# A change to a kernel

A Trainium2 kernel in raw Bass. Each change is traced through the code before it is run; then its result is given, and at the end why.

## The inputs

From the reference program:

~~~python
D_MODEL = 1024
BATCH = 1
SEQ = 512
DEPTH = 1
D_CONV = 1024
CONV_WIDTH = 31
RWKV_HEAD = 64
RWKV_HEADS = D_MODEL // RWKV_HEAD
D_RWKV = RWKV_HEADS * RWKV_HEAD
DECAY_LORA = 64
AAA_LORA = 64
TS_WIDTH = 3 * D_RWKV + DECAY_LORA + AAA_LORA
SPLITS = (D_CONV, 2 * D_CONV, 3 * D_CONV, 3 * D_CONV + TS_WIDTH, 3 * D_CONV + TS_WIDTH + D_RWKV, 3 * D_CONV + TS_WIDTH + D_RWKV + D_MODEL)
D_IN = 3 * D_CONV + TS_WIDTH + D_RWKV + 2 * D_MODEL
RWKV_SPLITS = (D_RWKV, 2 * D_RWKV, 3 * D_RWKV, 3 * D_RWKV + DECAY_LORA)
RMS_EPS = 1e-6
LN_EPS = 1e-5
GN_EPS = 64e-5
L2_EPS = 1e-12
DEPTH_2 = 2
CHUNK = 64
N_META = 16
Q_BLOCK = 128
N_A = max(1, DEPTH_2 // 2)
N_B = DEPTH_2 - N_A
N_HEADS = 8
A_HEAD_DIM = D_MODEL // N_HEADS
A_KV_HEADS = 2
IDX_HEADS = 8
IDX_DIM = 64
TOPK_MAX = 256
A_Q = N_HEADS * A_HEAD_DIM
A_KV = A_KV_HEADS * A_HEAD_DIM
A_IDXQ = IDX_HEADS * IDX_DIM
A_IN = A_Q + 2 * A_KV + A_IDXQ + IDX_DIM + IDX_HEADS
B_HEAD_DIM = D_MODEL // (2 * N_HEADS)
def setup_inputs(seed=0):
    out = dict(first_inputs(seed))
    for name, value in second_inputs(seed + 1).items():
        if name != "x":
            out[name + "_2"] = value
    return out
def setup_inputs(seed=0):
    import zlib
    import numpy as np
    out = dict(_drawn_inputs(seed))
    spreads = {}
    factors = {'ada_b': 3.27,
     'conv_b': 7.898,
     'conv_ln_b': 8.0,
     'rwkv_w2': 7.831,
     'rwkv_a0': 3.773,
     'rwkv_gn_b': 7.48,
     'qn_a_2': 5.697,
     'kn_a_2': 5.196,
     'lam_q1_2': 4.857,
     'lam_k1_2': 4.694,
     'lam_q2_2': 6.633,
     'conv_b_2': 4.414,
     'kn_b_2': 3.287,
     'qn_b_2': 3.739,
     'subln_b_2': 2.695}
    for name, (base, spread) in spreads.items():
        noise = np.random.default_rng([zlib.crc32(name.encode()), seed]).standard_normal(out[name].shape)
        drawn = base * np.exp(spread * noise) if base else spread * noise
        out[name] = __import__('jax').numpy.asarray(drawn.astype(out[name].dtype))
    for name, factor in factors.items():
        out[name] = (out[name] * factor).astype(out[name].dtype)
    return out
~~~

## The kernel

This version passes the check below. Parts that the changes do not touch are left out, as marked.

~~~python
from contextlib import ExitStack
from itertools import chain
import math
import numpy as np
import concourse.bass as bass
from concourse import mybir
F32 = mybir.dt.float32
F32R = mybir.dt.float32r
ALU = mybir.AluOpType
ACT = mybir.ActivationFunctionType
P = 128
S = 512
# ... lines 13 to 16 left out
DECAY = math.exp(-0.5)
NEG = -1.0e30
# ... lines 19 to 28 stand in the diff
          + 2 * "sgrgrdsgrgrdsgrdgrgg" + "sgrgrdsgrgrdgrgrgraag" + "grgragrgrgrgrgraagr" + 2 * "grgragrgrgrgrgraag"
          + "ga" + 3 * ("aaga" "aaga" "aagag") + 3 * "aaga" + 7 * "aagag" + 2 * "aaga" + 3 * ("aagag" "aaga" "aagag") + "aaga"
# ... lines 31 to 33 left out
VEC = {}
def _columns():
    at = 0
    for name, n in [("c", 8), ("ada_b", 24), ("norm_g", 8), ("conv_k", 31 * 8), ("conv_b", 8),
# ... lines 38 to 43 left out
        VEC[name] = at
        at += n
    VEC["end"] = at
_columns()
NV = VEC["end"]
CI, CONE, CBLK, CPAIR, CLEV = 0, 128, 256, 384, 512
# ... lines 50 to 52 left out
NC = CEPS + 8
EPS = (1e-6, 1e-5, 64e-5)
NG = 656
WIDTH = [144, 272, 400, 528]
# ... lines 57 to 65 stand in the diff
        for kp in range(4):
            units.append(("ada", g, kp, 8))
    for j in range(8):
        units.append(("w_in", 1024 + j * P, 0, 8))
# ... lines 70 to 85 stand in the diff
    for j in range(4):
        units.append(("a_in", 1536 + j * P, 0, 8))
    for j in range(2):
        units.append(("a_in", 1024 + j * P, 0, 8))
    for j in range(2):
        units.append(("a_in", 1280 + j * P, 0, 8))
    for j in range(8):
        units.append(("a_in", j * P, 0, 8))
    for k0 in range(0, 8, 2):
        for j in range(8):
            units.append(("a_out", j * P, k0, 2))
# ... lines 97 to 159 left out
    def up(self, step, *key):
        name = SIGNAL_OF[step]
        n = self.n[name] = self.n.get(name, 0) + 1
        assert not self.known or self.value[(step, *key)] == n, (step, key)
        assert self.known or (step, *key) not in self.value, (step, key)
        self.value[(step, *key)] = n
        return self.sems[name], 1
    def at(self, step, *key):
        assert not self.known or (step, *key) in self.value, (step, key)
        return self.sems[SIGNAL_OF[step]], self.value.get((step, *key), 1)
class Waits:
    def __init__(self, engine):
        self.engine, self.seen = engine, {}
    def wait_ge(self, sem, value):
        if self.seen.get(id(sem), 0) < value:
            self.seen[id(sem)] = value
            self.engine.wait_ge(sem, value)
# ... lines 177 to 179 left out
def build(nc, wall, xT, vecs, consts, onehot, relt, lora, metaT, outT, gdram, odram):
    ctx = ExitStack()
    with ctx:
        tally = Tally(lambda name: ctx.enter_context(nc.semaphore("s_" + name)))
        up, at = tally.up, tally.at
        base = 16512
        room = 229344
        def sb(name, off, cols, dt=F32, parts=P):
            assert base + off + cols * 4 <= room, (name, off + cols * 4)
            return nc.alloc_sbuf_tensor_at(name, [parts, cols], dt, offset=base + off)
        def grid(t, k):
            return t.rearrange("p (k n) -> p k n", k=k)
        PS = ctx.enter_context(nc.psum_tensor("PS", [P, 8, 512], F32))
        s_raw = [ctx.enter_context(nc.semaphore(f"s_raw{i}")) for i in range(NRAW)]
        s_c, s_x, s_tab, s_gd, s_lora, s_od, s_res, s_meta, s_tz, s_out = (
            ctx.enter_context(nc.semaphore(n)) for n in
            ("s_c", "s_x", "s_tab", "s_gd", "s_lora", "s_od", "s_res", "s_meta", "s_tz", "s_out"))
        s_ol = [ctx.enter_context(nc.semaphore(n)) for n in ("s_ol0", "s_ol1")]
# ... lines 198 to 205 left out
        vec = keep("vec", NV)
        con = keep("con", NC)
        mod = keep("mod", 24)
# ... lines 209 to 216 left out
        ident, ones, blk = cst(CI), cst(CONE), cst(CBLK)
        omu, ka1, kk256 = own[:, 0:25], own[:, 25:33], own[:, 33:41]
        hhi = grid(sb("hhi", top, 8 * S, F32R), 8)
        hlo = grid(sb("hlo", top + 16384, 8 * S, F32R), 8)
        u = grid(sb("u", top + 32768, 8 * 542), 8)
        uv = u[:, :, 30:542]
        z1 = top + 32768 + 8 * 542 * 4
# ... lines 224 to 253 left out
        Rp, oc, og_, sqo, os_ = (tmp(n, S) for n in ("Rp", "oc", "og_", "sqo", "os"))
# ... lines 255 to 262 left out
        Ph = grid(tmp("Ph", S), 8)
# ... lines 264 to 275 left out
        yhi = grid(sb("yhi", z1 + 4096, 8 * S, F32R), 8)
        ylo = grid(sb("ylo", z1 + 20480, 8 * S, F32R), 8)
        keep8 = grid(sb("keep8", z1 + 36864, 8 * S), 8)
        mm = grid(sb("mm", z1 + 53248, 8 * S), 8)
        t1b = grid(sb("t1b", z1 + 69632, 2 * S), 2)
# ... lines 281 to 287 stand in the diff
        Hx = H[:, :, 16:T]
        x2 = grid(sb("x2", z1 + 20480, 8 * S), 8)
        assert HOFF - 2 * 8 * T * 4 >= z1 + 53248
        sq3, acc3 = grid(sb("sq_f", z1 + 44672, 2 * S), 2), grid(sb("acc_f", z1 + 48768, 2 * S), 2)
        rstd3 = sb("rstd_f", z1 + 52864, S)
        sqm = grid(sb("sqm", z1 + 54912, 128), 8)
        NOFF = HOFF - 2 * 8 * T * 4
        m = [top]
        def blockmem(name, cols, dt=F32, parts=P):
            t = sb(name, m[0], cols, dt, parts)
# ... lines 298 to 347 left out
        def halves(n, b):
            if n <= 512:
                return [(PS[:, b, 0:n], 0, n)]
            return [(PS[:, b, 0:HT], 0, HT), (PS[:, b + 1, 0:HT], HT, HT)]
# ... lines 352 to 359 left out
        units = plan_units()
        NU = len(units)
        offs, slot, LO = [], [], []
        n = s = 0
        for what, _, _, nk in units:
# ... lines 365 to 371 left out
        ada_unit = {unit[1:3]: i for i, unit in enumerate(units) if unit[0] == "ada"}
# ... lines 373 to 390 left out
        def run(order, **parts):
            for name in order:
                next(parts[name], None)
            for part in parts.values():
                for _ in part:
                    pass
        shifts = [unit for j in range(-2, 9) for unit in fills(j) if unit[0] in ("low", "mix")]
        def nothing():
            return iter(())
# ... lines 400 to 408 left out
        def tensor(e):
            on = Waits(e)
            count = Count()
# ... lines 412 to 430 left out
            def full(*args, **kw):
                for _ in product(*args, **kw):
                    pass
# ... lines 434 to 480 left out
            free = {2: [("mod", 3)], 3: [("mrow", 2)], 4: [("gsb",)], 5: [("gsb",)]}
            left = {0: ("sg", 7), 1: ("u", 7)}
            def bank(key, *then):
                b = 2 + turns[0] % 4
                turns[0] += 1
                for step in free[b]:
                    on.wait_ge(*at(*step))
                free[b] = then
                banks[key] = b
                return b
            def fill(j):
                for kind, p, n in fills(j):
# ... lines 493 to 499 stand in the diff
                on.wait_ge(s_lora, 16)
                b = bank(("w", j), ("s_w", j))
                b2 = bank(("a", j), ("aa", j))
                on.wait_ge(*at("lw"))
                e.matmul(PS[:, b, :], lor[0:64, j * P:(j + 1) * P], lw[0:64, :], start=True, stop=True).then_inc(*up("lora_w", j))
                e.matmul(PS[:, b2, :], lor[64:128, j * P:(j + 1) * P], lw[64:128, :], start=True, stop=True).then_inc(*up("lora_a", j))
                yield
                b = bank(("kk", j), ("kk_max", j))
                on.wait_ge(*at("kk_sq", j))
                e.matmul(PS[:, b, :], blk, tB[:, :], start=True, stop=True).then_inc(*up("kk_sum", j))
                yield
                yield
                yield
                yield
            def core(j):
# ... lines 515 to 616 left out
            def side(j):
                on.wait_ge(*at("Rp", j))
                on.wait_ge(*at("Ph", j))
                for c in range(1, 8):
                    o = 64 * (c // 2)
                    on.wait_ge(*at("S", j, c - 1))
                    if c < 7:
                        for rows in rowsof:
                            e.matmul(PS[rows, 6 + c % 2, 256 + o:320 + o], Ph[rows, c, :], Sc[rows, (c - 1) % 2, :],
                                     start=False, stop=True, skip_group_check=True)
                    for rows in rowsof:
                        q = e.matmul(PS[rows, 6 + c % 2, o:o + 64], Sc[rows, (c - 1) % 2, :], Rp[rows, c * 64:c * 64 + 64],
                                     start=False, stop=True, skip_group_check=True)
                    q.then_inc(*up("O_sum", j, c))
                    yield
                yield
                b = bank(("gn_mean", j), ("gn_mean", j))
                on.wait_ge(*at("oc", j))
                e.matmul(PS[:, b, :], blk, oc[:, :], start=True, stop=True).then_inc(*up("oc_sum", j))
                yield
                b = bank(("gn_var", j), ("gn_log", j))
                on.wait_ge(*at("gn_sq", j))
                e.matmul(PS[:, b, :], blk, sqo[:, :], start=True, stop=True).then_inc(*up("gn_sum", j))
                yield
# ... lines 641 to 649 stand in the diff
                b = 4 + j % 2
                if j > 1:
                    on.wait_ge(*at("mm", j - 2))
                else:
# ... lines 654 to 682 stand in the diff
                full("conv_out", yhi, ylo, halves(S, b), (lambda k: on.wait_ge(*at("y2", k))) if j == 0 else None)
            for j in range(8):
# ... lines 685 to 692 stand in the diff
                for step in free2[b]:
                    on.wait_ge(*at(*step))
                free2[b] = then
                return b
            def bank_free(b, *then):
                for step in free2[b]:
                    on.wait_ge(*at(*step))
                free2[b] = then
# ... lines 701 to 704 left out
            def sums(src, n, b, mat):
# ... lines 706 to 804 left out
            def attend_a():
# ... lines 806 to 821 left out
                def turn(n):
                    h, i = steps[n]
                    q0, nq, w = rows_of(i)
                    L = La[:, n % 3, :]
# ... lines 826 to 901 left out
            def attend():
# ... lines 903 to 926 left out
                def turn(n):
                    h, i = steps[n]
                    q0, nq, w = rows_of(i)
                    L = Lb[:, 2 * (n % 3), :]
# ... lines 931 to 981 left out
        def scalar(e):
            on = Waits(e)
            count = Count()
# ... lines 985 to 989 left out
            def act(out, src, func, **kw):
                if func in (ACT.Ln, ACT.Exp):
                    log_exp()
                elif func in (ACT.Sigmoid, ACT.Silu, ACT.Tanh):
                    table[0] = func
                return e.activation(out, src, func, **kw)
# ... lines 996 to 1004 left out
            def passed():
                ahead(count.take() + 3)
# ... lines 1007 to 1010 left out
            def power(dst, n, b, scale, eps, log, rsqrt):
                log_exp()
                act(sv(dst[:, 0:n], n), psv(n, b), ACT.Ln, scale=scale, bias=epscol[eps]).then_inc(*up(*log))
                on.wait_ge(*at(*log))
                act(dst[:, 0:n], dst[:, 0:n], ACT.Exp, scale=-0.5).then_inc(*up(*rsqrt))
# ... lines 1016 to 1043 left out
            def fill(j):
                for kind, p, n in fills(j):
# ... lines 1046 to 1048 left out
                    src = PS[:, k % 2, :]
                    on.wait_ge(*at("unit", count.next - 1))
                    if kind in ("low", "mix"):
                        mu = 24 if kind == "low" else 8 * n + p
                        on.wait_ge(*at("shift_zero"))
                        q = shifts.index((kind, p, n))
                        if q == 2:
                            on.wait_ge(*at("low", 0, 0))
# ... lines 1057 to 1059 left out
                        act(zs[q % 2][:, 1:S + 1], src, ACT.Identity,
                            scale=col("rwkv_mu", mu)).then_inc(*up("shifted", kind, p, n))
                    elif kind == "rog":
# ... lines 1063 to 1068 stand in the diff
                            on.wait_ge(*at("bonus", 6))
                            on.wait_ge(*at("bv", 6))
# ... lines 1071 to 1074 left out
                        act(sg8[:, p, :], src, ACT.Sigmoid).then_inc(*up("gate_sg", p))
                    yield
            def prep(j):
# ... lines 1078 to 1082 left out
                on.wait_ge(*at("mix", j, 1))
                act(tB[:, :], kx[j % 2][:, :], ACT.Square, scale=kk256[:, j:j + 1]).then_inc(*up("kk_sq", j))
# ... lines 1085 to 1105 left out
            def core(j):
# ... lines 1107 to 1136 left out
                act(PQ[:, 4:8, :], by4(PS[:, banks["PQ", j, 1], :]), ACT.Copy, scale=-1.0).then_inc(*up("PQ_end", j))
# ... lines 1138 to 1140 left out
            def side(j):
                for _ in range(7):
                    yield
                on.wait_ge(*at("O_sum", j, 7))
                act(by_parity(oc[:, :]), two_banks((6, 7), 0), ACT.Copy).then_inc(*up("oc", j))
                yield
                on.wait_ge(*at("gn_mean", j))
                act(sqo[:, :], oc[:, :], ACT.Square).then_inc(*up("gn_sq", j))
                yield
                on.wait_ge(*at("gn_sum", j))
                power(sqo, S, banks["gn_var", j], 1.0 / 64, 64e-5, ("gn_log", j), ("gn_rs", j))
                yield
# ... lines 1153 to 1200 stand in the diff
                on.wait_ge(*at("mixed", j))
                if j == 0:
                    on.wait_ge(*at("unit", h_last))
                act(mhi[:, j, :], mm[:, j, :], ACT.Copy).then_inc(*up("m_hi", j))
            for j in range(8):
                passed()
                on.wait_ge(*at("x2", j))
                if j == 0:
                    on.wait_ge(*at("m", 7))
                act(Hx[:, j, :], x2[:, j, :], ACT.Copy, scale=col("final_g", j)).then_inc(*up("H0", j))
# ... lines 1211 to 1213 left out
                act(nhi[:, j, :], H[:, j, :], ACT.Copy, scale=col("ln_attn_g_2", j)).then_inc(*up("n0_hi", j))
# ... lines 1215 to 1420 left out
            def attend():
# ... lines 1422 to 1426 left out
                def scores(n):
# ... lines 1428 to 1430 left out
                    for s in range(2):
                        L = Lb[0:nq, 2 * (n % 3) + s, 0:w]
                        act(L, L, ACT.Exp, bias=cell(n, s, 1), accum_out=cell(n, s, 2)).then_inc(*up("b_exp", n, s))
                def weights(n):
                    h, i = steps[n]
                    q0, nq, w = rows_of(i)
                    L = Lb[0:nq, 2 * (n % 3), 0:w]
# ... lines 1438 to 1464 left out
                for n in range(N + 6):
# ... lines 1466 to 1480 left out
                    if n >= 10 and n % 5 == 0:
                        h = n // 5 - 2
                        on.wait_ge(*at("ob_f", h))
                        act(ohi_b[:, h, :], oTb[:, h % 3, :], ACT.Copy).then_inc(*up("ob_hi", h))
# ... lines 1485 to 1490 left out
            assert count.next == NU
        def vector(e):
            on = Waits(e)
            count = Count()
            gate_free = [False]
            def gate_step(i):
                g, kp = units[i][1:3]
                on.wait_ge(s_raw[i % NRAW], 16 * (i // NRAW + 1))
                for k in range(2):
# ... lines 1500 to 1511 stand in the diff
                    if units[i][0] == "ada":
                        gate_step(i)
                    elif LO[i] == "lo_dve":
                        w = slice(0, units[i][3] * P)
                        on.wait_ge(*at("hi", i))
                        e.tensor_tensor(wlo[slot[i]][:, w], raw[i % NRAW][:, w], whi[slot[i]][:, w].bitcast(F32),
                                        ALU.subtract).then_inc(*up("lo_dve", i))
            def passed():
                ahead(count.take() + 3)
                return count.next - 1
            def steps_of_product():
                for _ in range(7):
                    yield
                passed()
            def accumulate(k, src, dst, name, first_free=None):
                if k == 0:
                    e.tensor_copy(dst, src).then_inc(*up(name, k))
                else:
                    on.wait_ge(*at(name, k - 1))
                    e.tensor_tensor(dst, dst, src, ALU.add).then_inc(*up(name, k))
            def groups(g):
                for kp in range(4):
                    i = 4 * g + kp
                    on.wait_ge(s_raw[i % NRAW], 16 * (i // NRAW + 1))
                    for k in range(2):
                        sck = sc[:, 2 * kp + k:2 * kp + k + 1]
                        r = raw[i % NRAW][:, k * 512:(k + 1) * 512]
                        name = ("mod_part", g) if kp == 3 and k else ("ada_dve", i) if k else ("mod_half", i)
                        if kp == k == 0:
                            if g == 3:
                                on.wait_ge(*at("mod_sum", 1))
                            e.tensor_scalar(macc[:, :], r, sck, None, ALU.mult).then_inc(*up(*name))
                        else:
                            on.wait_ge(*(at("mod_half", i) if k else at("ada_dve", i - 1)))
# ... lines 1546 to 1552 stand in the diff
                accumulate(k, sq0[:, k % 2, :], acc0[:, :], "x_squares")
            on.wait_ge(*at("x_rstd"))
# ... lines 1555 to 1557 left out
            mod_end(0)
            mod_end(1)
            groups(3)
            mod_end(2)
            mod_end(3)
            count.next = count.done = 16
# ... lines 1564 to 1566 left out
            on.wait_ge(*at("mod", 3))
# ... lines 1568 to 1597 left out
            conv = convolution()
            def bg(n):
                for _ in range(n):
                    next(conv, None)
            def taps(n):
                for _ in range(n):
                    next(conv, None)
                    yield
# ... lines 1606 to 1617 left out
            def fill(j):
                for kind, p, n in fills(j):
                    yield from steps_of_product()
                    k = made[0]
                    made[0] += 1
                    if kind in ("low", "mix"):
                        mu = 24 if kind == "low" else 8 * n + p
                        dst = lw if kind == "low" else (rr, kx, vx)[n][p % 2]
                        q = shifts.index((kind, p, n))
                        on.wait_ge(*at("cols"))
                        on.wait_ge(*at("shifted", kind, p, n))
                        if p > 1:
                            on.wait_ge(*at(*(("bonus", p - 2), ("K", p - 2), ("turned", "V", p - 2))[n]))
                        e.scalar_tensor_tensor(dst[:, :], PS[:, k % 2, :], omu[:, mu:mu + 1], zs[q % 2][:, 0:S],
                                               ALU.mult, ALU.add).then_inc(*up(kind, p, n))
                    yield
            def prep(j):
# ... lines 1635 to 1673 left out
            def core(j):
# ... lines 1675 to 1716 left out
                e.tensor_tensor(Ph.rearrange("p (t r) n -> p r t n", r=2), two_banks(bb, 256), eye, ALU.add).then_inc(*up("Ph", j))
# ... lines 1718 to 1722 left out
            def side(j):
                for c in range(1, 7):
                    on.wait_ge(*at("O_sum", j, c))
                    state(j, c)
                    yield
                yield
                yield
                on.wait_ge(*at("oc_sum", j))
                e.scalar_tensor_tensor(oc[:, :], PS[:, banks["gn_mean", j], :], -1.0 / 64, oc[:, :], ALU.mult,
                                       ALU.add).then_inc(*up("gn_mean", j))
                yield
                yield
                on.wait_ge(*at("gn_rs", j))
                e.scalar_tensor_tensor(oc[:, :], oc[:, :], col("rwkv_gn_g", j), sqo[:, :], ALU.mult,
                                       ALU.mult).then_inc(*up("gn_g", j))
                on.wait_ge(*at("gn_g", j))
                e.scalar_tensor_tensor(oc[:, :], oc[:, :], col("rwkv_gn_b", j), bv[j % 2][:, :], ALU.add,
                                       ALU.add).then_inc(*up("gn_b", j))
                on.wait_ge(*at("gn_b", j))
                on.wait_ge(*at("rog", j))
                if j:
                    on.wait_ge(s_od, 16 * j)
                e.tensor_tensor(os_[:, :], oc[:, :], og_[:, :], ALU.mult).then_inc(*up("os", j))
                yield
            for _ in fill(-2):
# ... lines 1748 to 1768 stand in the diff
                for k in range(2, 8):
                    on.wait_ge(*at("conv_add", k - 1))
                    e.tensor_tensor(acc2[:, :], acc2[:, :], uv[:, k, :],
                                    ALU.add).then_inc(*(up("conv_add", k) if k < 7 else up("conv_sum")))
# ... lines 1773 to 1779 stand in the diff
                    e.tensor_tensor(uv[:, k, :], uv[:, k, :], mean[:, :], ALU.subtract).then_inc(*up("conv_centred", k))
                    on.wait_ge(*at("conv_square", k))
                    accumulate(k, t1b[:, k % 2, :], acc1[:, :], "conv_sq")
                    if k % 2:
                        yield
# ... lines 1785 to 1807 stand in the diff
            for j in range(8):
                i = passed()
                on.wait_ge(*at("unit", i))
                on.wait_ge(*at("gsig", j))
                e.tensor_tensor(sg8[:, j, :], PS[:, j % 4, :], sg8[:, j, :], ALU.mult).then_inc(*up("gated", j))
                on.wait_ge(*at("gated", j))
                e.tensor_tensor(mm[:, j, :], mm[:, j, :], sg8[:, j, :], ALU.add).then_inc(*up("mixed", j))
                on.wait_ge(*at("m_hi", j))
                e.tensor_tensor(mlo[:, j, :], mm[:, j, :], mhi[:, j, :].bitcast(F32), ALU.subtract).then_inc(*up("m", j))
            def operand_lo(k, gcol, name):
                e.scalar_tensor_tensor(nlo[:, k, :], H[:, k, :], gcol, nhi[:, k, :].bitcast(F32), ALU.mult,
                                       ALU.subtract).then_inc(*up(name, k))
# ... lines 1820 to 1823 left out
                accumulate(j, sq3[:, :, :], acc3[:, :, :], "x3_squares")
            for j in range(8):
# ... lines 1826 to 1835 stand in the diff
            later = []
            def flush():
# ... lines 1838 to 1843 left out
            def normed():
                b = a_pair()
                i = passed()
                flush()
                return b, i
            def evac(dst, b, i, *name):
                on.wait_ge(*at("unit", i))
# ... lines 1851 to 1936 left out
            def rounds():
                for i in (3, 2, 1, 0):
# ... lines 1939 to 1943 left out
                    src, many, thr, n = sc_, 16, mx8[:, 7:8], 0
                    if w == 144:
                        on.wait_ge(*at("round", i, 0))
                        e.tensor_scalar(Swk[:, 0:w], sc_, -1.0, None, ALU.mult).then_inc(*up("round", i, 1))
                        src, many, thr, n = Swk[:, 0:w], 3, cnt[:, 2:3], 1
                    for r8 in range(many):
# ... lines 1950 to 1952 left out
                        if r8 < many - 1:
# ... lines 1954 to 1956 left out
                            src = Swk[:, 0:w]
# ... lines 1958 to 2122 left out
            def attend():
# ... lines 2124 to 2128 left out
                def scores(n, s):
                    h, i = steps[n]
                    q0, nq, w = rows_of(i)
                    L = Lb[0:nq, 2 * (n % 3) + s, 0:w]
# ... lines 2133 to 2141 left out
                def inverse(n):
                    sums = cells(n, 2)
# ... lines 2144 to 2147 left out
                def weights(n):
                    h, i = steps[n]
                    q0, nq, w = rows_of(i)
                    L, sums = [Lb[0:nq, 2 * (n % 3) + s, 0:w] for s in range(2)], cells(n, 2)
# ... lines 2152 to 2203 left out
        def gpsimd(e):
            on = Waits(e)
            count = Count()
# ... lines 2207 to 2213 left out
            def passed():
                ahead(count.take() + 3)
# ... lines 2216 to 2225 left out
            def fill(j):
                for _ in fills(j):
                    yield from steps_of_product()
                    yield
            def prep(j):
                yield
                yield
                yield
                yield
                on.wait_ge(*at("kk", j))
                on.wait_ge(*at("exi", j))
                if j > 1:
                    on.wait_ge(*at("Rp", j - 2))
                def by_chunk(ap):
                    return ap.rearrange("p t (r n) -> p t r n", r=2)
                ex = exi.rearrange("p (t r) n -> p t r n", r=2)
                e.tensor_tensor(by_chunk(AR[j % 2][:, :, 0, :]), by_chunk(by4(kk[:, :])), ex[:, :, :, 0:64], ALU.mult).then_inc(*up("A", j))
                on.wait_ge(*at("mix", j, 0))
                e.tensor_tensor(by_chunk(AR[j % 2][:, :, 1, :]), by_chunk(by4(rr[j % 2][:, :])), ex[:, :, :, 1:65],
                                ALU.mult).then_inc(*up("R", j))
                on.wait_ge(*at("k_mod", j))
                on.wait_ge(*at("exo", j))
                if j:
                    on.wait_ge(*at("turned", "B", j - 1))
                e.tensor_tensor(Kf[:, :], kx[j % 2][:, :], exo[:, :], ALU.mult).then_inc(*up("K", j))
                yield
            def core(j):
# ... lines 2253 to 2264 left out
                for lev in range(1, 6):
# ... lines 2266 to 2270 left out
                    elif lev < 5:
                        on.wait_ge(*at("W_sum", j, lev - 1))
                        off(lev + 1)
                    elif lev == 5:
# ... lines 2275 to 2278 left out
                yield
                yield
# ... lines 2281 to 2289 stand in the diff
                on.wait_ge(*at("stats_first"))
                for k in range(8):
# ... lines 2292 to 2299 left out
            def made_a():
                while units[count.next][0] in ("a_in", "a_out"):
                    what, _, k0, nk = units[count.next]
# ... lines 2303 to 2344 left out
        def sync(e):
# ... lines 2346 to 2356 left out
            e.dma_start(vec[:, :], vecs).then_inc(s_c, 16)
            e.dma_start(con[:, :], consts).then_inc(s_c, 16)
# ... lines 2359 to 2368 left out
                loads(25 + k)
            first = 36
# ... lines 2371 to 2380 stand in the diff
            on.wait_ge(*at("m", 7))
            e.dma_start(x2[:, :, :], xT.rearrange("(k p) n -> p k n", p=P)).then_inc(s_res, 16)
# ... lines 2383 to 2390 left out
            loads(NU)
# ... lines 2392 to 2424 left out
def lay_out(x):
    two = {n[:-2]: np.asarray(a) for n, a in x.items() if n.endswith("_2")}
    x = {n: np.asarray(a) for n, a in x.items()}
    a_in = np.concatenate([two["w_in_a"][0], np.zeros((1024, 56), np.float32)], axis=1)
# ... lines 2429 to 2432 left out
    both = np.arange(1024).reshape(2, 8, 64).transpose(1, 0, 2).reshape(-1)
# ... lines 2434 to 2460 left out
def kernel(**inputs):
# ... lines 2462 to 2467 left out
    args = [nc.dram_tensor(n, a.shape, _mybir.dt.from_np(a.dtype), kind="ExternalInput").ap() for n, a in arrays.items()]
    out = nc.dram_tensor("out_T", (1024, 512), _mybir.dt.float32, kind="ExternalOutput").ap()
    gdram = nc.dram_tensor("g_rows", (8, P, NG), _mybir.dt.float32, kind="Internal").ap()
    odram = nc.dram_tensor("o_rows", (1024, 512), _mybir.dt.float32, kind="Internal").ap()
# ... lines 2472 to 2474 left out
~~~

## The check

Each version is built for the chip and then run in the instruction-level simulator with its race detector on. The run must end, and the outputs must be finite and agree with the reference within bounds. A version can fail by a data race, a semaphore race, a deadlock, NaN or inf, wrong values, a read of memory that it has not written, or a refusal by the build. The simulator fills memory that was never written with NaN and refuses most reads of bytes that still belong to an earlier tile. The race detector takes semaphore waits and drains, with what follows from them, as order. Queue order serves between TensorE's matmuls and transposes, except in the row-tile case below; on another engine it does not order a compute instruction's write after an earlier compute instruction's read, whatever the distance. It also counts as data races, when nothing orders them, two engines on one PSUM bank and 32-partition quadrant, reads included; two matmuls from different row tiles of one tiling mode into one bank and quadrant; and two Pool instructions in which different Q7 cores both read or both write the same 16 partitions, the cores being counted from each operand's start partition. A wait on an engine's compute instruction covers its earlier compute instructions. Most reads of SBUF or PSUM bytes last written under another tensor's name are refused, padding included.

## Change 1, to the kernel above

~~~diff
--- before.py
+++ after.py
@@ -19,10 +19,11 @@
 LOW = -3.0e38
 LAM_INIT = 0.8 - 0.6 * math.exp(-0.3)
 NRAW, NSPL = 5, 3
-ON_POOL = ("w_in", "a_in", "out", "a_out", "b_out", "conv_out")
+ON_POOL = ("w_in", "rwkv_out", "a_in", "out", "a_out", "b_out", "conv_out")
 BEFORE = "pffftpfffftpfffffpfffffpftffffff"
 PERIOD = ("c" "sc" "sc" "sc" "sc" "s" "fftftftftftff" "cscpsc" "t" "cpsc" "cpsc" "tt" "csc" "tt" "cccps" "ffffftfff"
           "c" "fpffftftftff" "cc" "ftftftftffff")
+LAST = ("fft" + 6 * "sfft" + "sffy" "sfffy" "sfffyt" "sfffy" "fffyffyffy" "s" "fffy" + 35 * "ft")
 SLOT = 1024
 FIRST = 4
 SELECT = ("g" * 16 + 3 * "gggsggdggg" + "gsggdgrgrgrgrgr" + "grgrgrsgrgrdggg" + "sgrgrdgrsgrdgggg" + "sgrgrdgrgrgggg"
@@ -57,9 +58,11 @@
 def fills(j):
     if j < -1:
         return [("low", 0, 0)] + [("mix", 0, n) for n in range(3)]
+    if j == 8:
+        return [("gate", 6, 0), ("gate", 7, 0), ("rog", 7, 0)] + [("og", n, 0) for n in range(8)]
     out = [("rog", j - 1, 0)] if j > 0 else []
     out += [("mix", j + 2, n) for n in range(3)] if j < 6 else []
-    return out + [("gate", g, 0) for g in {6: (0, 1, 2), 7: (3, 4, 5), 8: (6, 7)}.get(j, ())]
+    return out + [("gate", g, 0) for g in {6: (0, 1, 2), 7: (3, 4, 5)}.get(j, ())]
 def plan_units():
     units = []
     for g in range(4):
@@ -70,16 +73,15 @@
         units.append(("w_in", j * P, 0, 8))
     for j in range(-2, 9):
         for kind, p, n in fills(j):
-            base = {"low": 6144, "mix": 3072 + 1024 * n, "rog": 6272, "gate": 8320}[kind]
+            base = {"low": 6144, "mix": 3072 + 1024 * n, "rog": 6272, "gate": 8320, "og": 2048}[kind]
             units.append(("w_in", base + p * P, 0, 8))
     for j in range(8):
         units.append(("rwkv_out", j * P, 0, 8))
-        units.append(("ada", 4 + j // 4, j % 4, 8))
-    for base in (2048, 7296):
-        for j in range(8):
-            units.append(("w_in", base + j * P, 0, 8))
+    for j in range(8):
+        units.append(("w_in", 7296 + j * P, 0, 8))
     for j in range(8):
         units.append(("conv_out", j * P, 0, 8))
+        units.append(("ada", 4 + j // 4, j % 4, 8))
     for j in range(8):
         units.append(("out", j * P, 0, 8))
     units.append(("a_in", 2048, 0, 8))
@@ -281,7 +283,7 @@
         sg8 = grid(sb("sg8", z1 + 73728, 8 * S), 8)
         acc1, acc2 = sb("acc2", z1 + 90112, S), sb("accs2", z1 + 92160, S)
         rstd1, mean = sb("rstd2", z1 + 94208, S), sb("mean2", z1 + 96256, S)
-        gates = [sb("macc2", z1 + 98304, S), sb("macc3", z1 + 100352, S)]
+        gates = [t1b[:, 0, :], t1b[:, 1, :]]
         mhi, mlo = hhi, hlo
         HOFF = room - base - 8 * T * 4
         H = grid(sb("H", HOFF, 8 * T), 8)
@@ -493,7 +495,7 @@
                     b = made[0] % 2
                     made[0] += 1
                     on.wait_ge(*at(*left[b]))
-                    left[b] = {"low": ("low", 0, 0), "mix": ("mix", p, n), "rog": ("rog", p), "gate": ("gate_sg", p)}[kind]
+                    left[b] = {"low": ("low", 0, 0), "mix": ("mix", p, n), "rog": ("rog", p), "gate": ("gate_sg", p), "og": ("og", p)}[kind]
                     yield from product("w_in", hhi, hlo, halves(S, b))
                     yield
             def prep(j):
@@ -641,9 +643,10 @@
             for _ in fill(-2):
                 pass
             run(BEFORE, c=nothing(), s=nothing(), p=prep(0), f=fill(-1), t=nothing())
-            for j in range(9):
-                run(PERIOD, c=core(j) if j < 8 else nothing(), s=side(j - 1) if j else nothing(),
-                    p=prep(j + 1) if j < 7 else nothing(), f=fill(j), t=nothing())
+            for j in range(8):
+                run(PERIOD, c=core(j), s=side(j - 1) if j else nothing(), p=prep(j + 1) if j < 7 else nothing(), f=fill(j),
+                    t=nothing())
+            run(LAST, s=side(7), f=fill(8), t=nothing(), y=nothing())
             def y_ready(k):
                 on.wait_ge(*at("y", k))
             for j in range(8):
@@ -654,29 +657,18 @@
                     for step in free[b]:
                         on.wait_ge(*at(*step))
                 full("rwkv_out", yhi, ylo, halves(S, b), y_ready if j == 0 else None)
-            for j in range(8):
-                on.wait_ge(*(at(*left[j]) if j < 2 else at("og", j - 2)))
-                full("w_in", hhi, hlo, halves(S, j % 2))
-                if j == 2:
-                    for step in free[2]:
-                        on.wait_ge(*at(*step))
+                if j == 5:
+                    on.wait_ge(*at("oc", 7))
                     on.wait_ge(*at("conv_sum"))
-                    e.matmul(PS[:, 2, :], ones, acc2[:, :], start=True, stop=True).then_inc(*up("mean_sum"))
-                if j == 7:
-                    for step in free[3]:
-                        on.wait_ge(*at(*step))
-                    on.wait_ge(*at("conv_sq", 7))
-                    e.matmul(PS[:, 3, :], ones, acc1[:, :], start=True, stop=True).then_inc(*up("var_sum"))
-            for g in (4, 5):
-                on.wait_ge(*(at("mod", 4) if g == 5 else at("mean")))
-                on.wait_ge(*at("ada_dve", ada_unit[g, 3]))
-                for n in range(4):
-                    q = e.matmul(PS[:, 2, n:n + 1], gates[g - 4][:, n * P:(n + 1) * P], con[:, CONE:CONE + 1], start=True, stop=True)
-                q.then_inc(*up("mod_sum", g))
+                    e.matmul(PS[:, 6, :], ones, acc2[:, :], start=True, stop=True).then_inc(*up("mean_sum"))
             for j in range(8):
                 b = j % 4
-                on.wait_ge(*(at("og", 6 + j) if j < 2 else at("mod", 5) if j == 2 else at("conv_log") if j == 3 else at("gsig", j - 4)))
+                for step in (left[b],) if j < 2 else free[b] if j < 4 else (("gsig", j - 4),):
+                    on.wait_ge(*at(*step))
                 full("w_in", hhi, hlo, halves(S, b))
+                if j == 2:
+                    on.wait_ge(*at("conv_sq", 7))
+                    e.matmul(PS[:, 7, :], ones, acc1[:, :], start=True, stop=True).then_inc(*up("var_sum"))
             for j in range(8):
                 b = j % 4
                 on.wait_ge(*(at("gsig", j + 4) if j < 4 else at("gated", j - 4)))
@@ -685,8 +677,15 @@
                 b = j % 4
                 on.wait_ge(*(at("gated", j + 4) if j < 4 else at("x2", j - 4)))
                 full("out", mhi, mlo, halves(S, b), (lambda k: on.wait_ge(*at("m", k))) if j == 0 else None)
+                for g in (4, 5) if j == 0 else ():
+                    on.wait_ge(*at("ada_dve", ada_unit[g, 3]))
+                    on.wait_ge(*at("mm", 7))
+                    for n in range(4):
+                        q = e.matmul(PS[:, g, n:n + 1], gates[g - 4][:, n * P:(n + 1) * P],
+                                     con[:, CONE:CONE + 1], start=True, stop=True)
+                    q.then_inc(*up("mod_sum", g))
             turn2 = [0]
-            free2 = {0: [("x2", 5)], 2: [("x2", 7)], 4: [("mm", 7)], 6: [("oc", 7)]}
+            free2 = {0: [("x2", 5)], 2: [("x2", 7)], 4: [("mod", 5)], 6: [("mean",), ("conv_log",)]}
             def pair_of_banks(*then):
                 b = 2 * (turn2[0] % 2)
                 turn2[0] += 1
@@ -1063,6 +1062,9 @@
                         if p:
                             on.wait_ge(*at("os", p - 1))
                         act(og_[:, :], src, ACT.Silu).then_inc(*up("rog", p))
+                    elif kind == "og":
+                        on.wait_ge(*at("y", p))
+                        act(keep8[:, p, :], src, ACT.Silu).then_inc(*up("og", p))
                     else:
                         room = min(p, 3)
                         if room < 3:
@@ -1153,48 +1155,50 @@
             for _ in fill(-2):
                 pass
             run(BEFORE, c=nothing(), s=nothing(), p=prep(0), f=fill(-1), t=nothing())
-            for j in range(9):
-                run(PERIOD, c=core(j) if j < 8 else nothing(), s=side(j - 1) if j else nothing(),
-                    p=prep(j + 1) if j < 7 else nothing(), f=fill(j), t=nothing())
-            on.wait_ge(*at("os", 7))
-            on.wait_ge(s_od, 128)
-            for k in range(8):
-                if k % 4 == 0:
-                    on.wait_ge(s_ol[k // 4], 64)
-                act(yhi[:, k, :], keep8[:, k, :], ACT.Copy).then_inc(*up("y_hi", k))
+            def cut_rows():
+                for k in range(8):
+                    if k == 0:
+                        on.wait_ge(*at("Ph", 7))
+                    if k < 7:
+                        on.wait_ge(s_ol[k // 4], (64, 48)[k // 4])
+                    else:
+                        on.wait_ge(*at("os", 7))
+                    act(yhi[:, k, :], keep8[:, k, :] if k < 7 else os_[:, :], ACT.Copy).then_inc(*up("y_hi", k))
+                    yield
+            for j in range(8):
+                run(PERIOD, c=core(j), s=side(j - 1) if j else nothing(), p=prep(j + 1) if j < 7 else nothing(), f=fill(j),
+                    t=nothing())
+            run(LAST, s=side(7), f=fill(8), t=nothing(), y=cut_rows())
+            def squares(*ks):
+                for k in ks:
+                    on.wait_ge(*at("conv_centred", k))
+                    if k >= 2:
+                        on.wait_ge(*at("conv_sq", k - 2))
+                    act(t1b[:, k % 2, :], uv[:, k, :], ACT.Square).then_inc(*up("conv_square", k))
             for j in range(8):
                 passed()
-            rw_last = [i for i in range(NU) if units[i][0] == "rwkv_out"][-1]
+                if j >= 6:
+                    squares(2 * j - 12, 2 * j - 11)
+            rw_last = count.next - 1
             for j in range(8):
                 passed()
                 on.wait_ge(*at("unit", count.next - 1))
                 if j == 0:
-                    on.wait_ge(*at("y", 7))
-                act(keep8[:, j, :], PS[:, j % 2, :], ACT.Silu).then_inc(*up("og", j))
-                if 3 <= j <= 6:
-                    for k in (2 * j - 6, 2 * j - 5):
-                        on.wait_ge(*at("conv_centred", k))
-                        if k >= 2:
-                            on.wait_ge(*at("conv_sq", k - 2))
-                        act(t1b[:, k % 2, :], uv[:, k, :], ACT.Square).then_inc(*up("conv_square", k))
-                if j == 7:
+                    on.wait_ge(*at("mm", 7))
+                act(sg8[:, j, :], PS[:, j % 4, :], ACT.Sigmoid).then_inc(*up("gsig", j))
+                if j < 2:
+                    squares(2 * j + 4, 2 * j + 5)
+                if j == 2:
                     on.wait_ge(*at("var_sum"))
-                    power(rstd1, S, 3, 1.0 / 1024, 1e-5, ("conv_log",), ("conv_rstd",))
-            for j in range(8):
-                passed()
-                unit = count.next - 1
-                if j == 0:
+                    power(rstd1, S, 7, 1.0 / 1024, 1e-5, ("conv_log",), ("conv_rstd",))
+                if j == 3:
                     for k in range(8):
                         on.wait_ge(*at("conv_normed", k))
                         act(uv[:, k, :], uv[:, k, :], ACT.Silu, bias=col("conv_ln_b", k)).then_inc(*up("conv_silu", k))
                     on.wait_ge(*at("unit", rw_last))
-                for k in (0, 1, 2) if j == 0 else (j + 2,) if j < 6 else ():
+                for k in {5: (0, 1, 2), 6: (3, 4), 7: (5, 6, 7)}.get(j, ()):
                     on.wait_ge(*at("conv_gated", k))
                     act(yhi[:, k, :], uv[:, k, :], ACT.Copy).then_inc(*up("y2_hi", k))
-                on.wait_ge(*at("unit", unit))
-                if j == 0:
-                    on.wait_ge(*at("mm", 7))
-                act(sg8[:, j, :], PS[:, j % 4, :], ACT.Sigmoid).then_inc(*up("gsig", j))
             h_last = count.next - 1
             for j in range(8):
                 passed()
@@ -1500,12 +1504,10 @@
                     sck = sc[:, 2 * kp + k:2 * kp + k + 1]
                     r = raw[i % NRAW][:, k * 512:(k + 1) * 512]
                     if kp == k == 0:
-                        if g == 4:
-                            on.wait_ge(s_od, 128)
-                        e.tensor_scalar(gates[g - 4][:, :], r, sck, None, ALU.mult).then_inc(*up("gate_half", i))
+                        e.tensor_scalar(gates[g - 4], r, sck, None, ALU.mult).then_inc(*up("gate_half", i))
                     else:
                         on.wait_ge(*(at("gate_half", i) if k else at("ada_dve", i - 1 if units[i - 1][0] == "ada" else ada_unit[g, kp - 1])))
-                        e.scalar_tensor_tensor(gates[g - 4][:, :], r, sck, gates[g - 4][:, :], ALU.mult,
+                        e.scalar_tensor_tensor(gates[g - 4], r, sck, gates[g - 4], ALU.mult,
                                                ALU.add).then_inc(*up(("gate_half", "ada_dve")[k], i))
             def ahead(upto):
                 for i in count.ahead(upto):
@@ -1546,7 +1548,8 @@
                             e.scalar_tensor_tensor(macc[:, :], r, sck, macc[:, :], ALU.mult, ALU.add).then_inc(*up(*name))
             def mod_end(g):
                 on.wait_ge(*at("mod_sum", g))
-                e.tensor_tensor(mod[:, 4 * g:4 * g + 4], PS[:, 2, 0:4], vec[:, VEC["ada_b"] + 4 * g:VEC["ada_b"] + 4 * g + 4],
+                sums = PS[:, 2, 0:4] if g < 4 else PS[:, g, 0:4]
+                e.tensor_tensor(mod[:, 4 * g:4 * g + 4], sums, vec[:, VEC["ada_b"] + 4 * g:VEC["ada_b"] + 4 * g + 4],
                                 ALU.add).then_inc(*up("mod", g))
             for k in range(8):
                 on.wait_ge(*at("x_sq", k))
@@ -1748,21 +1751,16 @@
                 pass
             bg(4)
             run(BEFORE, c=nothing(), s=nothing(), p=prep(0), f=fill(-1), t=taps(BEFORE.count("t")))
-            for j in range(9):
-                run(PERIOD, c=core(j) if j < 8 else nothing(), s=side(j - 1) if j else nothing(),
-                    p=prep(j + 1) if j < 7 else nothing(), f=fill(j), t=taps(PERIOD.count("t") + 24 * (j == 8)))
-            for k in range(8):
-                on.wait_ge(*at("y_hi", k))
-                e.tensor_tensor(ylo[:, k, :], keep8[:, k, :], yhi[:, k, :].bitcast(F32), ALU.subtract).then_inc(*up("y", k))
-            bg(15)
+            def cut_rows():
+                for k in range(8):
+                    on.wait_ge(*at("y_hi", k))
+                    e.tensor_tensor(ylo[:, k, :], keep8[:, k, :] if k < 7 else os_[:, :], yhi[:, k, :].bitcast(F32),
+                                    ALU.subtract).then_inc(*up("y", k))
+                    yield
             for j in range(8):
-                i = passed()
-                bg(9)
-                on.wait_ge(*at("unit", i))
-                on.wait_ge(*at("gate_sg", j))
-                e.tensor_tensor(mm[:, j, :], PS[:, 4 + j % 2, :], sg8[:, j, :], ALU.mult).then_inc(*up("mm", j))
-            for _ in conv:
-                pass
+                run(PERIOD, c=core(j), s=side(j - 1) if j else nothing(), p=prep(j + 1) if j < 7 else nothing(), f=fill(j),
+                    t=taps(PERIOD.count("t")))
+            run(LAST, s=side(7), f=fill(8), t=taps(LAST.count("t")), y=cut_rows())
             def norm_steps():
                 on.wait_ge(*at("conv", 7))
                 e.tensor_tensor(acc2[:, :], uv[:, 0, :], uv[:, 1, :], ALU.add).then_inc(*up("conv_add", 1))
@@ -1773,7 +1771,7 @@
                     if k % 3 == 1:
                         yield
                 on.wait_ge(*at("mean_sum"))
-                e.tensor_scalar(mean[:, :], PS[:, 2, :], 1.0 / 1024, None, ALU.mult).then_inc(*up("mean"))
+                e.tensor_scalar(mean[:, :], PS[:, 6, :], 1.0 / 1024, None, ALU.mult).then_inc(*up("mean"))
                 yield
                 on.wait_ge(*at("mean"))
                 for k in range(8):
@@ -1785,23 +1783,27 @@
                 yield
             ns = norm_steps()
             for j in range(8):
+                i = passed()
+                bg(5)
+                on.wait_ge(*at("unit", i))
+                on.wait_ge(*at("gate_sg", j))
+                e.tensor_tensor(mm[:, j, :], PS[:, 4 + j % 2, :], sg8[:, j, :], ALU.mult).then_inc(*up("mm", j))
+                if j == 3:
+                    for _ in conv:
+                        pass
+                if j >= 3:
+                    next(ns)
+            for j in range(8):
                 passed()
                 next(ns, None)
-            for _ in ns:
-                pass
-            mod_end(4)
-            mod_end(5)
-            for j in range(8):
-                passed()
-                if j == 0:
+                if j == 3:
                     on.wait_ge(*at("conv_rstd"))
                     for k in range(8):
                         e.scalar_tensor_tensor(uv[:, k, :], uv[:, k, :], col("conv_ln_g", k), rstd1[:, :], ALU.mult,
                                                ALU.mult).then_inc(*up("conv_normed", k))
-                for k in (0, 1, 2) if j == 0 else (j + 2,) if j < 6 else ():
+                for k in {5: (0, 1, 2), 6: (3, 4), 7: (5, 6, 7)}.get(j, ()):
                     on.wait_ge(*at("conv_silu", k))
-                    if j == 0 and k == 0:
-                        on.wait_ge(*at("og", 7))
+                    on.wait_ge(*at("og", k))
                     e.tensor_tensor(uv[:, k, :], uv[:, k, :], keep8[:, k, :], ALU.mult).then_inc(*up("conv_gated", k))
                     on.wait_ge(*at("y2_hi", k))
                     e.tensor_tensor(ylo[:, k, :], uv[:, k, :], yhi[:, k, :].bitcast(F32), ALU.subtract).then_inc(*up("y2", k))
@@ -1826,10 +1828,12 @@
                 i = passed()
                 if j:
                     rest(j - 1)
-                on.wait_ge(*at("unit", i))
                 if j == 0:
+                    mod_end(4)
+                    mod_end(5)
                     on.wait_ge(s_res, 16)
                     on.wait_ge(*at("mod", 5))
+                on.wait_ge(*at("unit", i))
                 e.scalar_tensor_tensor(x2[:, j, :], PS[:, j % 4, :], mod[:, 16 + j:17 + j], x2[:, j, :], ALU.mult,
                                        ALU.add).then_inc(*up("x2", j))
             rest(7)
@@ -2281,9 +2285,9 @@
             for _ in fill(-2):
                 pass
             run(BEFORE, c=nothing(), s=nothing(), p=prep(0), f=fill(-1), t=nothing())
-            for j in range(9):
-                run(PERIOD, c=core(j) if j < 8 else nothing(), s=nothing(),
-                    p=prep(j + 1) if j < 7 else nothing(), f=fill(j), t=nothing())
+            for j in range(8):
+                run(PERIOD, c=core(j), s=nothing(), p=prep(j + 1) if j < 7 else nothing(), f=fill(j), t=nothing())
+            run(LAST, s=nothing(), f=fill(8), t=nothing(), y=nothing())
             while units[count.next][0] != "a_in":
                 passed()
             def scale_h():
@@ -2371,10 +2375,12 @@
             for j in range(8):
                 first += len(fills(j - 1))
                 loads(first + len(fills(j)) + 6)
-                on.wait_ge(*at("os", j))
-                e.dma_start(odram[j * P:(j + 1) * P, :], os_[:, :]).then_inc(s_od, 16)
-            on.wait_ge(s_od, 128)
-            for k in range(8):
+                if j < 7:
+                    on.wait_ge(*at("os", j))
+                    e.dma_start(odram[j * P:(j + 1) * P, :], os_[:, :]).then_inc(s_od, 16)
+            on.wait_ge(s_od, 112)
+            on.wait_ge(*at("KV_sum", 7))
+            for k in range(7):
                 e.dma_start(keep8[:, k, :], odram[k * P:(k + 1) * P, :]).then_inc(s_ol[k // 4], 16)
             last = {units[i][0]: i for i in range(NU)}
             loads(last["conv_out"] + 8)
~~~

### Trace

1. The diff, in order.
 - `ON_POOL` gains `rwkv_out`; `LAST` is a new issue string.
 - `fills(8)` becomes gate 6, gate 7, rog 7, og 0..7 (11 units). The `ada` units of groups 4 and 5 move from between `rwkv_out` to between `conv_out`.
 - `gates` become `t1b[:, 0, :]` and `t1b[:, 1, :]`.
 - Tensor: `left` gains og; period 8 becomes `run(LAST, ...)`; `mean_sum` moves to bank 6, `var_sum` to bank 7, `mod_sum` 4 and 5 to banks 4 and 5; `free2` changes.
 - Scalar: og in `fill`, `cut_rows`, `squares`, and new places for `conv_log`, silu and y2_hi.
 - Vector: `gate_step` loses its `s_od` wait; `mod_end` picks its bank; `cut_rows`; conv, norm and gating are moved.
 - Pool runs `LAST`. Sync stores seven `os_` rows, waits `s_od` 112 and `KV_sum` 7, and loads seven `keep8` rows.

2. `LAST` by count. The f's are 2+12+2+3+3+3+7+3+35 = 70; s is 11, y is 8, t is 43. Vector `fill` takes eight calls a product (seven yields, then the evacuation), so 11 products need 88 and `run` drains the other 18. By f count, gate 6 is at f8, gate 7 at f16, rog 7 at f24, og 0 at f32, og 7 at f88. The y's stand at f16, 19, 22, 25, 28, 30, 32 and 35; s7 stands just before y0, s10 before f23, s11 after f32.

3. Can side(7) and `cut_rows` lock? Scalar call s8 waits `O_sum` 7, issued by TensorE at s7. TensorE at s9 waits `oc`, from scalar s8. Vector s9 waits `oc_sum`; scalar s10 issues `gn_rs`; vector s11 waits `gn_rs` and `rog` 7, which scalar issued at f24. The last y comes after s11, and scalar's `on.wait_ge(*at("os", 7))` needs exactly that vector s11. Vector y6, before s11, needs only y_hi 6. No cycle.

4. Does og overwrite `keep8` too early? `on.wait_ge(*at("y", p))` precedes each write; y0 is issued at f16 and og 0 at f32, and y7 at f35 precedes og 7. `y` p follows y_hi p, so both readers of the row are covered. Row 7 is never loaded, and never read before og 7: both cuts use `os_` for k = 7.

5. Row transfers. `s_od` receives 7 × 16 = 112, and the sync wait asks for 112. `s_ol[0]` gets 64 and `s_ol[1]` 48; the scalar asks `(64, 48)[k // 4]`. Each wait is a full total, which the Trainium skill's DMA page requires for "all landed". Vector os 7 waits `s_od` 112 before rewriting `os_`. The old waits for 128 on scalar, vector and sync are all removed in the hunks. Sync depends on no part of side(7) before these loads: its last producers are os 6 and `KV_sum` 7. Weight loads then reach six units into fills(8), whose last needs the slot of the first, split by the three-ahead calls of fills(7).

6. Do early rows land on live bytes? `yhi` is z1+4096..20480 and `ylo` z1+20480..36864, now written while side(7) still has to read bv. The explicit guard is `Ph` 7 on scalar, and for `keep8` it is `KV_sum` 7. Addresses of the `tmp` buffers are left out, so this overlap cannot be settled. Likewise gate 6 writes sg8 at z1+86016..88064 at f8, after s3, where it formerly came after scalar's `O_sum` 7 wait. The waits for p ≥ 3 are left out. The printed lines show no collision here; it stays open.

7. Norm steps. `next(ns)` runs at rwkv_out j = 3..7: adds to k = 4; adds to 7 with `conv_sum`; `mean`; k = 0, 1; k = 2, 3. Two calls in the merge loop do 4, 5 and 6, 7. None of the five bare `next` calls meets the end. Conv is drained at j = 3 before the first. TensorE at j = 5 waits `conv_sum`, produced after mm 4. Scalar squares pairs at rwkv_out j = 6, 7 and merge j = 0, 1, in the same pairs. Does a scalar waiting there starve TensorE? `rwkv_out` 6 and 7 need their `hi` cuts, which scalar's three-ahead calls issue before `squares(0, 1)`, and mm 4 and 5, already issued before vector reaches centred 0. No lock.

8. Banks 6 and 7. `mean_sum` waits `oc` 7, whose activation reads both banks, so the side(7) sums there are finished. Bank 7 is written later. `free2[6]` waits `mean` (vector read of 6) and `conv_log` (scalar read of 7). Banks 0 and 1 wait `left`, now the last two og reads; banks 2 and 3 wait their `free` lists; j ≥ 4 waits `gsig`. The Trainium skill's PSUM page makes any two engines on one bank and quadrant an error, and each reader here is waited for.

9. `var_sum` follows merge j = 2, waiting `conv_sq` 7 from vector's merge j = 1. Scalar makes `conv_rstd` at j = 2, vector normalises at j = 3, scalar applies Silu at j = 3. Both then walk k = (0,1,2), (3,4), (5,6,7) at j = 5, 6, 7. Vector gates k, scalar cuts to `yhi`, vector writes `ylo`. The old matmul reads of `yhi` and `ylo` end at `rw_last`; scalar waits it, and `y2_hi` carries that order to vector. `rw_last = count.next - 1` is the last rwkv_out unit.

10. `t1b` as gate accumulators. Is the first write ordered after vector's own earlier reads, which queue order does not give? Lane 0 was last read by conv_sq 6, and accumulate k = 7 waits `conv_sq` 6. Lane 1 was last read by conv_sq 7: TensorE waits it before `var_sum`, scalar waits that before `conv_rstd`, vector waits `conv_rstd` at merge j = 3. The first `ada` unit of group 4 sits after conv_out 0, so a three-ahead call reaches it only about j = 6. Scalar's writes of `t1b` were waited through `conv_square`. The slices keep the name `t1b` and both lanes are overwritten in full by the first `tensor_scalar`. Closed.

11. `mod_sum` 4 and 5. After `out` j = 0 TensorE waits `ada_dve` of each group's last unit and `mm` 7, the last reader of banks 4 and 5. `ada`(5,3) follows conv_out 7, within vector's lookahead there. Vector calls `passed()` and then `mod_end`, with x2 afterwards, so TensorE needs nothing vector is holding. `free2[4]` waits `mod` 5, which covers `mod` 4 by being later on the same engine. `mod[:, 16:24]` is complete before x2 by `on.wait_ge(*at("mod", 5))`.

12. acc2, acc1, rstd1 and mean start after y 7 on vector and after TensorE's rwkv_out waits, so side(7)'s readers of whatever lay there are finished through `os` 7 and `y_hi` 7. mm also starts after y 7. `gsig` waits `mm` 7 before reusing sg8. `hhi` is released by `h_last`, still the last w_in unit.

13. Weighing. Every new semaphore count, bank handover and engine pairing that is printed closes. The riskiest new access is gate accumulation in `t1b` lane 1, closed by `on.wait_ge(*at("conv_rstd"))`. What remains open is step 6, early writes over temporaries of unseen address; if it failed it would be a data race or a refused read of bytes last written under another tensor's name. The explicit `Ph` 7 and `KV_sum` 7 guards do not prove it safe, but no printed line contradicts them. The forecast is a pass.

Verdict before the run: it passes the check (chance of passing: 70 in 100).

### Result

The version passed the check. It also gave the right result on a Trainium2 chip.

## Why change 1 passed

A near version failed with a data race:

~~~text
PsumBankConflict: PSUM bank conflict (core 0): DVE READ(PS) and the earlier PE WRITE(PS) both use PSUM bank 5, partitions 0-31, and nothing orders them: the earlier instruction is PE instruction #5789 and engine DVE is only synchronized with PE instructions through #5785.
Prior Instruction I-6617 :  PE Matmult out=[dt.float32@PS_set+2567:[[4096, 128], [1, 1]]] in=[dt.float32@con_61_set+128:[[1480, 128], [1, 1]], dt.float32@t1b_128_set+896:[[1024, 128], [1, 128]]] start_tensor_calc=True stop_tensor_calc=True tile_size=(128, 128) tile_position=(0, 0)  update:S[s_sums]++1
[cut]
~~~

From that version to this one:

~~~diff
--- before.py
+++ after.py
@@ -682,5 +682,5 @@
                     on.wait_ge(*at("mm", 7))
                     for n in range(4):
-                        q = e.matmul(PS[:, 5, 4 * g - 16 + n:4 * g - 15 + n], gates[g - 4][:, n * P:(n + 1) * P],
+                        q = e.matmul(PS[:, g, n:n + 1], gates[g - 4][:, n * P:(n + 1) * P],
                                      con[:, CONE:CONE + 1], start=True, stop=True)
                     q.then_inc(*up("mod_sum", g))
@@ -1549,5 +1549,5 @@
             def mod_end(g):
                 on.wait_ge(*at("mod_sum", g))
-                sums = PS[:, 2, 0:4] if g < 4 else PS[:, 5, 4 * g - 16:4 * g - 12]
+                sums = PS[:, 2, 0:4] if g < 4 else PS[:, g, 0:4]
                 e.tensor_tensor(mod[:, 4 * g:4 * g + 4], sums, vec[:, VEC["ada_b"] + 4 * g:VEC["ada_b"] + 4 * g + 4],
                                 ALU.add).then_inc(*up("mod", g))
~~~

The easiest place to break is the pair of gate sums. The old kernel put both groups in bank 2, and TensorE waited `at("mod", 4) if g == 5 else at("mean")`, so vector had read group 4 before group 5 was written. Change 1 removes that wait and issues both groups after `out` j = 0. Vector's `mod_end(4)` waits only `mod_sum` 4, so its read may overlap TensorE's writes for g = 5. The line that keeps this right is `PS[:, g, n:n + 1]`, with `sums` reading `PS[:, g, 0:4]`: group 4 is in bank 4, group 5 in bank 5.

The near version put both in bank 5. Its message names PE #5789, writing PS+2567 = 5*512+7 from t1b+896 = 512+384, so g = 5, n = 3. DVE is synchronized through #5785, four matmuls earlier, which fits the last one of g = 4. The DVE read is therefore likely `mod_end(4)`; the message does not print that instruction. The columns were disjoint (0 to 3 against 4 to 7). The deciding rule is in the message and the Trainium skill's PSUM page: two engines on one bank and quadrant collide whatever the columns.

Before either write, `at("mm", 7)` frees banks 4 and 5; `mod` 5 then guards bank 4's reuse.

The trace in hindsight. The forecast was right. Recounts agree: `LAST` has 70 f, 11 s, 8 y and 43 t; 11 products take 88 calls, 18 after the string; `s_od` totals 112. Steps 8 and 11 decided it, with banks 4 and 5 freed by `mm` 7. Step 11 did not ask whether `mod_end(4)` may overlap group 5's writes, the fault of the near version; the separate banks answer it. Step 6 stayed open because the temporaries' addresses are left out; the pass shows no race there in the simulator. Step 10's "about j = 6" rests on the left-out `Count`. The chip gave the right result.

To carry over. When a change removes a wait between two small PSUM results that another engine reads one after the other, check that the second result's matmuls write a different bank from the first result's read; disjoint columns of one bank do not help.
